# A change to a kernel

A Trainium2 kernel in raw Bass. Each change is traced through the code before it is run; then its result is given, and at the end why.

## The inputs

From the reference program:

~~~python
D_MODEL = 1024
BATCH = 1
SEQ = 128
DEPTH = 1
DEC_BATCH = 1
DEC_SEQ = 1024
PAST_LEN = 128
GRID_W = 64
MLA_HEADS = 4
MLA_NOPE = 128
MLA_ROPE = 64
MLA_QK = MLA_NOPE + MLA_ROPE
MLA_V = 128
Q_RANK = 512
KV_RANK = 256
ROPE_AXIS = MLA_ROPE // 2
ROPE_BASE = 10000.0
Q_BLOCK = 128
RET_HEADS = 4
RET_DK = 128
RET_DV = 128
RET_CHUNK = 128
IN_SIZES = (Q_RANK, KV_RANK, MLA_ROPE, RET_HEADS * RET_DK, RET_HEADS * RET_DK, RET_HEADS * RET_DV, RET_HEADS * RET_DV)
IN_DIM = Q_RANK + KV_RANK + MLA_ROPE + 2 * RET_HEADS * RET_DK + 2 * RET_HEADS * RET_DV
MIX_DIM = MLA_HEADS * MLA_V + RET_HEADS * RET_DV
PEER_HEADS = 8
PEER_QDIM = 256
PEER_HALF = PEER_QDIM // 2
N_KEYS = 128
N_EXPERTS = N_KEYS * N_KEYS
PEER_TOPK = 16
PEER_BLOCK = 128
EPS = 1e-6
kernel_name = "hybrid_mla_retention_peer_diffusion_step"
~~~

The reference program's inputs, by name, type and shape:

~~~text
x_prompt: float32 [1, 128, 1024]
x_sample: float32 [1, 1024, 1024]
c: float32 [1, 1024]
cache_ckv: float32 [1, 1, 128, 256]
cache_krope: float32 [1, 1, 128, 64]
state_ret: float32 [1, 1, 2, 4, 128, 128]
c_ctx: float32 [1024]
w_ada: float32 [1, 1024, 6144]
b_ada: float32 [1, 6144]
norm1_w: float32 [1, 1024]
w_in: float32 [1, 1024, 2880]
q_norm_w: float32 [1, 512]
w_uq: float32 [1, 512, 768]
kv_norm_w: float32 [1, 256]
w_ukv: float32 [1, 256, 1024]
q_head_norm_w: float32 [1, 192]
k_head_norm_w: float32 [1, 192]
ret_decay_logit: float32 [1, 2, 4]
ret_gn_w: float32 [1, 512]
w_out: float32 [1, 1024, 1024]
norm2_w: float32 [1, 1024]
w_pq: float32 [1, 1024, 2048]
sub_keys1: float32 [1, 128, 128]
sub_keys2: float32 [1, 128, 128]
u_table: float32 [1, 16384, 1024]
v_table: float32 [1, 16384, 1024]
~~~

## The kernel

This version passes the check below. Parts that the changes do not touch are left out, as marked.

~~~python
import itertools
import numpy as np
import concourse.bass as bass
from concourse import mybir
from contextlib import ExitStack
F32 = mybir.dt.float32
F32R = mybir.dt.float32r
U16 = mybir.dt.uint16
U32 = mybir.dt.uint32
BF16 = mybir.dt.bfloat16
F16 = mybir.dt.float16
ALU = mybir.AluOpType
ACT = mybir.ActivationFunctionType
AX = mybir.AxisListType
P = 128
D = 1024
KD = D // P
# ... lines 18 to 34 left out
SUMS = sum(n * w for n, w in SUM_ROWS)
# ... lines 36 to 38 left out
SPARSE = 3
# ... lines 40 to 64 left out
def column_constants():
    p = np.arange(P, dtype=np.float32)
    cols = np.stack([p + 1, P - p, P - 1 - p, p, np.full(P, EPS, np.float32), np.full(P, P, np.float32)], 1)
    widths = np.concatenate([np.full(n, w) for n, w in SUM_ROWS])
    starts = np.concatenate([[0], np.cumsum(widths)[:-1]])
    return np.concatenate([cols, np.tile(starts, (P, 1))], 1).astype(np.float32)
def rope_constants():
# ... lines 72 to 76 left out
    for axis, pos in enumerate((t // GRID_W, t % GRID_W)):
        ang = pos.astype(np.float32)[:, None] * freqs
        cos, sin = np.cos(ang).astype(np.float32), np.sin(ang).astype(np.float32)
        at = axis * 2 * nf
        out[1:TILES, :, 0, at:at + 2 * nf] = np.concatenate([cos, cos], 1).reshape(8, P, 2 * nf)
        out[1:TILES, :, 1, at:at + 2 * nf] = np.concatenate([-sin, sin], 1).reshape(8, P, 2 * nf)
    return np.ascontiguousarray(out.transpose(1, 0, 2, 3))
class Links:
    def __init__(self, eng, sem):
        self.eng, self.sem, self.base, self.n = eng, sem, 0, 0
    def at(self, base):
# ... lines 88 to 108 left out
def hold_clock(nc, keep, bank, n):
    for _ in range(n):
        nc.tensor.matmul(bank, keep.ident, keep.grid[:].rearrange("p a c -> p (a c)"), start=True, stop=True)
# ... lines 112 to 114 left out
    def sb(self, name, shape, dt=F32):
        return self.stack.enter_context(self.nc.sbuf_tensor(name, shape, dt))
    def ps(self, name, shape, dt=F32):
        return self.stack.enter_context(self.nc.psum_tensor(name, shape, dt))
def stage_modulation(nc, sem, m, keep, a):
    CHUNKS, ORDER = 12, (1, 0, 4, 3, 2, 5)
# ... lines 121 to 157 left out
    KP = KD // 4
    at = lambda c: ORDER[c // 2] * D + c % 2 * 512
    with nc.Block() as block:
        @block.sync
        def _(sp):
            def load(u):
                wait_count(sp, ada_lo_full, u - DEPTH + 1)
                c, q = divmod(u, QUARTERS)
                sp.dma_start(wada[u % DEPTH][:], wv[:, q * KU:(q + 1) * KU, at(c):at(c) + 512]).then_inc(raw_in[u % DEPTH], 16)
# ... lines 167 to 188 left out
        def _(pool):
            for q in range(4):
                part, raw = slice(q * KP, (q + 1) * KP), keep.w_raw[q % 2]
                pool.wait_ge(keep.w_in_in[q % 2], q // 2 * 16 + 16)
                pool.sem_inc(waited, 1)
                nc.gpsimd.tensor_copy(keep.w_hi[0][:, part, :], raw[:]).then_inc(first_hi, 1)
                pool.wait_ge(first_hi, q + 1)
                nc.gpsimd.tensor_sub(keep.w_lo[0][:, part, :], raw[:], keep.w_hi[0][:, part, :].bitcast(F32)).then_inc(first_split, 1)
# ... lines 197 to 240 left out
        def _(dve):
# ... lines 242 to 269 left out
            def biased(c):
# ... lines 271 to 273 left out
                nc.vector.tensor_add(mrow[c % 3], prow[0:4, c % 2, :], bias[:, at(c):at(c) + 512]).then_inc(rows_done, 1)
# ... lines 275 to 313 left out
        def _(act):
# ... lines 315 to 325 left out
            def squares(t):
                act.wait_ge(x_in[t], 16)
                nc.scalar.activation(hT[:].rearrange("p k c -> p (k c)"), xt[t], ACT.Square, accum_out=st[t][:, 0:1]).then_inc(ss, 1)
                act.wait_ge(ss, t + 1)
                nc.scalar.activation(st[t][:, 1:2], st[t][:, 0:1], ACT.Sqrt, scale=1.0 / D, bias=keep.cols[:, 4:5]).then_inc(rms, 1)
# ... lines 331 to 339 left out
            def gates(c):
                part, half = c // 2 - 4, slice(c % 2 * 512, c % 2 * 512 + 512)
                act.wait_ge(gate_full, c - 7)
                act.wait_ge(xn_full, 2)
                nc.scalar.activation(gate_rows[:, part, half], pgate[0:2, c % 2, :], ACT.Copy).then_inc(gate_kept, 1)
                if c % 2:
                    act.wait_ge(gate_kept, c - 7)
                    act.dma_start(keep.gate_dram[part], gate_rows[:, part]).then_inc(keep.gate_out, 16)
            for u in range(UNITS):
# ... lines 349 to 355 left out
                if u == 7:
                    squares(0)
                    squares(1)
# ... lines 359 to 368 left out
def stage_project(nc, sem, m, keep, a):
    CHUNKS, PARTS = IN_DIM // CHUNK, 4
    KP = KD // PARTS
# ... lines 372 to 406 left out
    with nc.Block() as block:
# ... lines 408 to 442 left out
        def _(pool):
            def split(c, s):
# ... lines 445 to 449 left out
                for q in range(PARTS):
                    part, raw = slice(q * KP, (q + 1) * KP), keep.w_raw[q % 2]
                    pool.wait_ge(keep.w_in_in[q % 2], c * (PARTS // 2 * 16) + (q // 2 * 16 + 16))
                    pool.sem_inc(waited, 1)
                    nc.gpsimd.tensor_copy(w_hi[s][:, part, :], raw[:]).then_inc(whi_full, 1)
                    pool.wait_ge(whi_full, c * PARTS + q + 1)
                    nc.gpsimd.tensor_sub(w_lo[s][:, part, :], raw[:], w_hi[s][:, part, :].bitcast(F32)).then_inc(w_full, 1)
            chunks(pool, split)
        @block.scalar
        def _(act):
            act.sem_inc(z_read, 3)
            def squares(t):
                s = t % 2
                act.wait_ge(x_in[s], t // 2 * 16)
                nc.scalar.activation(h_hi[t][:].rearrange("p k c -> p (k c)"), xt[s][:], ACT.Square, accum_out=st[s][:, 0:1]).then_inc(ss_done, 1)
                act.wait_ge(ss_done, t + 1)
                nc.scalar.activation(st[s][:, 1:2], st[s][:, 0:1], ACT.Sqrt, scale=1.0 / D, bias=keep.cols[:, 4:5]).then_inc(rms_done, 1)
# ... lines 467 to 476 left out
            def evict(c, t):
                act.wait_ge(z_full, (c + 1) * TILES + t + 1)
                bank = pz[t % 3]
                if isinstance(c, int) and c < 2:
                    nc.scalar.activation(keep.z1[:, t, c * CHUNK:(c + 1) * CHUNK], bank[:, 0:CHUNK], ACT.Copy).then_inc(z_read, 1)
                    return
                if isinstance(c, int):
                    nc.scalar.activation(keep.z1[:, t, 2 * CHUNK:Z_ATT], bank[:, 0:CHUNK - CUT], ACT.Copy)
                    wait_count(act, z_out[t % 3], t // 3 * 16)
                    nc.scalar.activation(zs[t % 3][:, 0:CUT], bank[:, CHUNK - CUT:CHUNK], ACT.Copy).then_inc(z_read, 1)
# ... lines 487 to 490 left out
                nc.scalar.activation(zs[t % 3][:], bank[:, 0:CHUNK], ACT.Copy).then_inc(z_read, 1)
# ... lines 492 to 496 left out
            for full in (ss_done, rms_done, mod_full):
                act.sem_inc(full, FIRST)
            squares(FIRST)
            for t in range(TILES):
                if t >= FIRST:
                    if t + 1 < TILES:
                        squares(t + 1)
# ... lines 504 to 517 left out
        def _(dve):
# ... lines 519 to 525 left out
            for full in (rstd_done, xn_full, hi_full, h_full):
                dve.sem_inc(full, FIRST)
# ... lines 528 to 571 left out
def stage_qkv(nc, named, m, keep, a):
# ... lines 573 to 614 left out
    with nc.Block() as block:
# ... lines 616 to 631 left out
        def _(pool):
# ... lines 633 to 651 left out
            for half in keep.q_halves:
                for b, other in enumerate((slice(ROPE, 2 * ROPE), slice(0, ROPE))):
                    last = nc.gpsimd.memset(half[other, 12 + b:16:2].bitcast(F32), 0.0)
# ... lines 655 to 660 left out
        def _(act):
# ... lines 662 to 706 left out
            def key_columns(t):
                cols = slice(t * P, (t + 1) * P)
# ... lines 709 to 718 left out
            def query_rest(t):
# ... lines 720 to 722 left out
                for b, own in enumerate((slice(0, ROPE), slice(ROPE, 2 * ROPE))):
# ... lines 724 to 744 left out
        def _(dve):
# ... lines 746 to 786 left out
            def query_low(t):
# ... lines 788 to 790 left out
                half = keep.q_halves[t % 2]
                nc.vector.tensor_sub(half[:, 4:8], pf[0][:], half[:, 0:4].bitcast(F32)).then_inc(qn_lo_kept, 1)
            def heads(t):
# ... lines 794 to 827 left out
                cols = slice(t * P, (t + 1) * P)
# ... lines 829 to 853 left out
        def _(pe):
# ... lines 855 to 875 left out
            def query(t):
# ... lines 877 to 880 left out
                for b in range(2):
                    cols = slice(b * 2 * QK, (b + 1) * 2 * QK)
# ... lines 883 to 938 left out
def stage_attention(nc, sem, m, keep, a):
# ... lines 940 to 963 left out
    late = lambda n: sum(whole(x) for x in range(n + 1))
# ... lines 965 to 967 left out
    with nc.Block() as block:
# ... lines 969 to 986 left out
        def _(pe):
            def scores(n, cuts):
# ... lines 989 to 995 left out
                for b in cuts:
# ... lines 997 to 999 left out
                    out, at = ps_s[n % 2][:, b, 0:width], first_key(n) * P + b * CUT3
                    keys = slice(at, at + width)
# ... lines 1002 to 1068 left out
        def _(dve):
# ... lines 1070 to 1080 left out
            def scaled(n):
                t, h = order[n]
                dve.wait_ge(rec_done, n + 1)
                dve.wait_ge(o_full, n + 1)
                nc.vector.tensor_scalar(keep.mix[:, t, h * P:(h + 1) * P], ps_o, sst[n % HEADS][:, 3:4], None, ALU.mult).then_inc(o_read, 1)
# ... lines 1086 to 1093 left out
            for n in range(N):
                maxima(n + 2)
                inverse(n)
                scaled(n)
                for p in range(len(pieces) * min(n, ENDS) // ENDS, len(pieces) * min(n + 1, ENDS) // ENDS):
                    turn_keys(p)
def key_pieces():
    done = (IN_DIM // CHUNK - 1) * EARLY_PIECES // 2
    return [(b, part) for b in range(N_KEYS // 4) for part in range(2 if b < done else 0, KD // PIECE)]
def turned_piece(nc, rows, raw):
    return nc.vector.transpose(rows.rearrange("p f k (r e) -> p e k f r", e=4), raw.rearrange("p e k (c f) -> p e k f c", f=4))
def wait_count(eng, sem, count):
    if not isinstance(count, int) or count > 0:
        eng.wait_ge(sem, count)
def stage_retention(nc, sem, m, keep, a):
# ... lines 1109 to 1159 left out
    with nc.Block() as block:
# ... lines 1161 to 1238 left out
        def _(pe):
# ... lines 1240 to 1273 left out
            def result(t):
# ... lines 1275 to 1284 left out
                for h in range(HEADS):
                    v = slice(h * P, (h + 1) * P)
# ... lines 1287 to 1368 left out
        def _(dve):
# ... lines 1370 to 1372 left out
            def chain(n):
# ... lines 1374 to 1376 left out
                for h in range(HEADS):
                    v = slice(h * P, (h + 1) * P)
# ... lines 1379 to 1398 left out
            def state(t):
# ... lines 1400 to 1408 left out
                for h in range(HEADS):
                    v = slice(h * P, (h + 1) * P)
                    last = nc.vector.scalar_tensor_tensor(out=s_f[:, v], in0=s_f[:, v], scalar=keep.cdec[:, h:h + 1],
                                                          in1=bank_s[:, h, :], op0=ALU.mult, op1=ALU.add)
                last.then_inc(sf_next, 1)
            def turn(t):
                if t < 0:
                    masked(0)
                    return
                dve.wait_ge(o_full, t + 1)
                wait_count(dve, var_full, t)
                for h in range(HEADS):
                    last = nc.vector.bn_stats(stats[:, h, :], bank_o[t % BANKS][:, h, :])
                last.then_inc(stats_full, 1)
                state(t)
                masked(t + 1)
                dve.wait_ge(stats_full, t + 1)
                wait_count(dve, on_full, t - 1)
                dve.sem_inc(waited, 1)
                for h in range(HEADS):
                    last = nc.vector.bn_aggr(mv[t % 2][:, h, :], stats[:, h, :])
                last.then_inc(var_full, 1)
                normalised(t - 1)
            def normalised(t):
                if t < 0:
                    return
                dve.wait_ge(std_full, t + 1)
                nc.vector.reciprocal(rs[:, 1, :], rs[:, 0, :]).then_inc(rec_full, 1)
                dve.wait_ge(rec_full, t + 1)
                wait_count(dve, mix_done, t)
                for h in range(HEADS):
                    last = nc.vector.tensor_scalar(on[:, h, :], bank_o[t % BANKS][:, h, :], mv[t % 2][:, h, 0:1], rs[:, 1, h:h + 1], ALU.subtract, ALU.mult)
                last.then_inc(on_full, 1)
                dve.wait_ge(on_full, t + 1)
                dve.wait_ge(sg_full, t * 2 + 2)
                nc.vector.tensor_mul(keep.mix[:, t, HV:2 * HV], on[:].rearrange("p h c -> p (h c)"), sg[t % GATES][:]).then_inc(mix_done, 1)
            order(chain, early, turn)
            normalised(TILES - 1)
            dve.wait_ge(mix_done, TILES)
# ... lines 1448 to 1454 stand in the diff
    sc = keep.mix[:, 2:4].rearrange("p t (g k) -> p (t g) k", k=P)
    xn, hs, mT, x1, small = keep.mix[:, 4], turned_place(5), turned_place(6), keep.mix[:, 7], keep.mix[:, 8]
    st = m.sb("st2", [P, 3])
    wc_lo, hs_hi, hs_lo = m.sb("wc_lo", [P, KD, G // 2, P], F32R), m.sb("hs_hi", [P, KD, P], F32R), m.sb("hs_lo", [P, KD, P], F32R)
    top = small[:, 0:G * TOPK].rearrange("p (g k) -> p g k", g=G)
    idx = m.sb("idx", [P, G, TOPK], U32)
    idxf = m.sb("idxf", [P, G, TOPK], F16)
    best = small[:, G * TOPK:G * TOPK + PAIRS].rearrange("p (h k) -> p h k", h=PEER_HEADS)
    selab = small[:, G * TOPK + PAIRS:G * TOPK + 3 * PAIRS].bitcast(U32).rearrange("p (a h k) -> p a h k", a=2, h=PEER_HEADS)
    sel, column = selab[:, 0], selab[:, 1]
    fifteen, fifteen_full = m.sb("fifteen", [P, 1], U32), sem("fifteen_full")
    mask = m.sb("column_mask", [P, PEER_HEADS, TOPK], U32)
    step1 = m.sb("step1", [P, PEER_HEADS, TOPK], F16)
    selabf = m.sb("sel_abf", [P, 2, PAIRS], F16)
    marks = m.sb("marks", [P, 2, TOPK, PAIRS], F16)
    pairs = small[:, G * TOPK + 3 * PAIRS:G * TOPK + 6 * PAIRS].rearrange("p (a h k) -> p a h k", a=3, h=PEER_HEADS)
    sums = m.sb("sums", [P, 2, PEER_HEADS])
    pT = m.ps("pT2", [P, KD, P])
    po = m.ps("po", [P, 2, 512])
# ... lines 1474 to 1480 stand in the diff
    hs_hi_full, hs_lo_full, wc_hi_full = sem("hs_hi_full"), sem("hs_lo_full"), sem("wc_hi_full")
    cand = whole(sc)[:, 0:PEER_HEADS * SUMS].rearrange("p (h c) -> p h c", h=PEER_HEADS)
    hot = keep.mix[:, 0:2, :].rearrange("p t c -> p (t c)").bitcast(F16).rearrange("p (s c x) -> p s c x", s=2, c=TOPK)
    READ = 3
    RAWS, ROWS, FIRST_PIECES = 3, 2, 9
    pieces = key_pieces()[-LATE_PIECES:]
    turned_at = lambda x: x.rearrange("p (e k c) -> p e k c", e=4, k=PIECE)
    raws = [turned_at(keep.pairsT[:].rearrange("p r t -> p (r t)")[:, i * D:(i + 1) * D]) for i in range(RAWS)]
    rows = [turned_at(marks[:, i].rearrange("p c x -> p (c x)").bitcast(F32)) for i in range(ROWS)]
    uT = a["uT"].rearrange("(m a) p k i -> m (a p) k i", a=4).rearrange("m (x e) k i -> m x e k i", e=4)
    u_rows = keep.u_rows.rearrange("(m x f) (k d) -> m x f k d", x=P, f=4, k=KD)
    piece_of = lambda src, p: src[pieces[p][0]][:, :, pieces[p][1] * PIECE:(pieces[p][1] + 1) * PIECE]
    u_in, row_out = [sem(f"late_keys_in{i}") for i in range(RAWS)], [sem(f"late_keys_out{i}") for i in range(ROWS)]
    turned, marks_full = sem("late_keys_turned"), sem("marks_full")
    sk_in, wp_in = sem("sk_in"), [sem(f"wp_in{i}") for i in range(PLACES)]
    wc_full, wc_read_a, wc_read_d = sem("wc_full"), sem("wc_read_a"), sem("wc_read_d")
    mx_full, mt_full, mT_full, mT_copied, po_full, x_in, x1_full, x1_out, ss, rms, rec, xn_full = (
        sem(x) for x in ("mx_full", "mt_full", "mT_full", "mT_copied", "po_full", "xt2_in", "x1_full", "x1_out", "ss2", "rms2", "rec2", "xn2_full"))
    ht_full, hs_full, h2_out, psc_full, sc_full, dve_t, e_in, e_out, pairs_full, pt_full, pairs_read, gated, idxf_full, step_full, hot_full, picked = (
        sem(x) for x in ("ht_full", "hs_full", "h2_out", "psc_full", "sc_full", "topk_dve", "e_in", "e_out",
                         "pairs_full", "pairsT_full", "pairs_read", "gated", "idxf_full", "step_full", "hot_full", "picked"))
    waited = sem("sort_waited")
    group = slice(DENSE_AT, DENSE_AT + GROUP * P)
    upper_full, lower_full = sem("shares_upper"), sem("shares_lower")
    LINKS, LATE, SPLIT = 20, 6, 4
    psc_half, sc_half = sem("psc_half"), sem("sc_half")
    last_tile = lambda t: isinstance(t, int) and t == TILES - 1
    GT, U_RING, ACT_RING = GROUP * P, 3, 4
    spare = w_out[:].rearrange("p k d -> p (k d)")
    h_late = spare[:, 0:KD * GT].rearrange("p (k t) -> p k t", k=KD)
    u_late = [spare[:, KD * GT + i * D:KD * GT + (i + 1) * D].rearrange("p (k c) -> p k c", k=KD) for i in range(U_RING)]
    act_late = [spare[:, KD * GT + U_RING * D + i * GT:KD * GT + U_RING * D + (i + 1) * GT] for i in range(ACT_RING)]
    h_late_in, u_late_in = sem("h_late_in"), [sem(f"u_late_in{i}") for i in range(U_RING)]
    late_full, late_gelu, late_out = sem("late_full"), sem("late_gelu"), [sem(f"late_out{i}") for i in range(ACT_RING)]
    xv = a["x"].rearrange("(t p) d -> t p d", p=P)
    wpv = a["w_pqT"].rearrange("(g p) d -> g p d", p=P)
    with nc.Block() as block:
        @block.sync
# ... lines 1519 to 1527 stand in the diff
                if not (isinstance(t, int) and t == 0):
                    sp.wait_ge(x1_out, t * 16)
                    sp.wait_ge(xn_full, t)
                    sp.sem_inc(waited, 1)
                    sp.dma_start(x1[:], xv[t]).then_inc(x_in, 16)
                sp.wait_ge(x1_full, t + 1)
                sp.dma_start(keep.x1_dram[t], x1[:]).then_inc(x1_out, 16)
                sp.wait_ge(hs_full, t + 1)
                sp.dma_start(keep.h2_dram[:, :, bass.ds(t * P, P)], hs[:]).then_inc(h2_out, 16)
            tile(0)
            with sp.Fori(1, TILES) as t:
                tile(t)
            sp.wait_ge(x1_out, 16 * TILES)
            sp.wait_ge(po_full, TILES)
            def load_late(i):
                wait_count(sp, late_full, i - U_RING + 1)
                sp.dma_start(u_late[i % U_RING], a["uT"][N_KEYS - AHEAD + i]).then_inc(u_late_in[i % U_RING], 16)
            for i in range(U_RING):
                load_late(i)
            sp.wait_ge(h2_out, 16 * TILES)
            sp.dma_start(h_late, keep.h2_dram[:, :, T - GT:T]).then_inc(h_late_in, 16)
            for i in range(U_RING, AHEAD_SORTED):
                load_late(i)
            for i in range(ACT_RING):
                sp.wait_ge(late_out[i], 16 * len(range(i, AHEAD_SORTED, ACT_RING)))
        def in_turns(eng, columns, scores, before, sort):
            before()
            def turn(t, projects=True, transposes=True, sorts=True):
                columns(t, projects, transposes)
                scores(t)
                if sorts:
                    sort(t - 1)
            turn(0, sorts=False)
            for t in range(1, READ):
                turn(t)
            with eng.Fori(READ, TILES - 2) as t:
                turn(t)
# ... lines 1565 to 1568 left out
        def _(pool):
# ... lines 1570 to 1596 left out
            def lower_h(t):
                pool.wait_ge(hs_hi_full, t + 1)
                nc.gpsimd.tensor_sub(hs_lo[:], hs[:], hs_hi[:].bitcast(F32)).then_inc(hs_lo_full, 1)
# ... lines 1600 to 1643 left out
            nc.gpsimd.tensor_sub(keep.parts[:, 1, 0:GT], keep.rest, keep.parts[:, 0, 0:GT]).then_inc(lower_full, 1)
            pool.wait_ge(lower_full, 1)
        @block.tensor
        def _(pe):
            pe.sem_inc(pt_full, 1)
            def transpose_mix(t):
                if isinstance(t, int) and t < SPILLED:
                    pe.wait_ge(mx_full, t + 1)
                else:
                    pe.wait_ge(mx_in, (t - SPILLED) * 16 + 16)
                rows = keep.mix[:, 0, D // 2:D] if isinstance(t, int) and t == 0 else mx[:]
                if isinstance(t, int) and t == 1:
                    pe.wait_ge(mT_full, 1)
                elif not (isinstance(t, int) and t == 0):
                    pe.wait_ge(hs_full, t - 1)
                    pe.wait_ge(pairs_read, t - 1)
                for k in range(KH):
                    last = nc.tensor.transpose(pT[:, KH + k, :], rows[:, k * P:(k + 1) * P], keep.ident)
                last.then_inc(mt_full, 1)
            def project(t):
                pe.wait_ge(mT_full, t + 1)
                if isinstance(t, int) and t < SPILLED:
                    pe.wait_ge(mT_copied, t + 1)
                else:
                    pe.wait_ge(mT_in, (t - SPILLED) * 16 + 16)
                wait_count(pe, gated, t)
                for half in range(2):
                    for k in range(KD):
                        last = nc.tensor.matmul(po[:, half, :], mT[:, k, :], w_out[:, k, half * 512:(half + 1) * 512], start=k == 0, stop=k == KD - 1)
                last.then_inc(po_full, 1)
            def transpose_h(t):
                pe.wait_ge(xn_full, t + 1)
                pe.wait_ge(mT_full, min(t + 2, TILES) if isinstance(t, int) else t + 2)
                wait_count(pe, pairs_read, t)
                for k in range(KD):
                    last = nc.tensor.transpose(pT[:, k, :], xn[:, k * P:(k + 1) * P], keep.ident)
                last.then_inc(ht_full, 1)
# ... lines 1681 to 1687 stand in the diff
                for b in banks:
                    groups = slice(4 * b - SPLIT_G, 4 * b - SPLIT_G + 4)
                    for k in range(KD):
                        nc.tensor.matmul(psc[:, 4 * b:4 * b + 4, :], hs_hi[:, k, :], wc_hi[:, k, groups, :], start=k == 0, stop=False)
                        nc.tensor.matmul(psc[:, 4 * b:4 * b + 4, :], hs_hi[:, k, :], wc_lo[:, k, groups, :], start=False, stop=False)
                pe.wait_ge(hs_lo_full, t + 1)
                for b in banks:
                    groups = slice(4 * b - SPLIT_G, 4 * b - SPLIT_G + 4)
                    for k in range(KD):
                        last = nc.tensor.matmul(psc[:, 4 * b:4 * b + 4, :], hs_lo[:, k, :], wc_hi[:, k, groups, :], start=False, stop=k == KD - 1)
                return last
            def pairs_to_columns(t):
                pe.wait_ge(pairs_full, t + 1)
                pe.wait_ge(hs_full, min(t + READ + 1, TILES) if isinstance(t, int) else t + (READ + 1))
                pe.wait_ge(pairs_read, t + READ)
                for n in range(3):
                    last = nc.tensor.transpose(pT[:, n, :], pairs[:, n].rearrange("p h k -> p (h k)"), keep.ident)
                last.then_inc(pt_full, 1)
            def before():
                pe.wait_ge(keep.w_out_in, 32)
                transpose_mix(0)
                project(0)
                transpose_mix(1)
# ... lines 1711 to 1717 stand in the diff
                        if before_n >= G:
                            pe.wait_ge(wc_read_d, G // 2 + before_n - G + 1)
                        elif before_n >= 0:
# ... lines 1721 to 1727 stand in the diff
                pe.wait_ge(wc_read_d, G // 2 + G)
            def columns(t, projects, transposes):
                transpose_h(t)
                if projects:
                    project(t + 1)
                if not isinstance(t, int) or t >= READ:
                    pairs_to_columns(t - READ)
                pe.wait_ge(hs_full, t + 1)
                wait_count(pe, sc_full, t)
                half = scores(t, (0, 1))
                if last_tile(t):
                    half.then_inc(psc_half, 1)
                if transposes:
                    transpose_mix(t + 2)
                split_scores(t, (2, 3)).then_inc(psc_full, 1)
            def down_late(i):
                pe.wait_ge(h_late_in, 16)
                pe.wait_ge(u_late_in[i % U_RING], i // U_RING * 16 + 16)
                pe.wait_ge(gated, TILES)
                wait_count(pe, late_gelu, i - 1)
                for k in range(KD):
                    last = nc.tensor.matmul(po[:, i % 2, 0:GT], u_late[i % U_RING][:, k, :], h_late[:, k, :], start=k == 0, stop=k == KD - 1)
                last.then_inc(late_full, 1)
            in_turns(pe, columns, lambda t: None, before, lambda t: None)
            pairs_to_columns(TILES - 3)
            for i in range(0, 5):
                down_late(i)
            pairs_to_columns(TILES - 2)
            for i in range(5, AHEAD_SORTED):
                down_late(i)
            pairs_to_columns(TILES - 1)
        @block.scalar
        def _(act):
            def mix_columns(t):
                act.wait_ge(mt_full, t + 1)
                wait_count(act, po_full, t)
                nc.scalar.activation(mT[:, KH:KD, :], pT[:, KH:KD, :], ACT.Copy).then_inc(mT_full, 1)
            def squares(t):
                act.wait_ge(x1_full, t + 1)
                nc.scalar.activation(xn[:], x1[:], ACT.Square, accum_out=st[:, 0:1]).then_inc(ss, 1)
                act.wait_ge(ss, t + 1)
                nc.scalar.activation(st[:, 1:2], st[:, 0:1], ACT.Sqrt, scale=1.0 / D, bias=keep.cols[:, 4:5]).then_inc(rms, 1)
            def scaled(t):
                act.wait_ge(rec, t + 1)
                nc.scalar.activation(xn[:], x1[:], ACT.Copy, scale=st[:, 2:3]).then_inc(xn_full, 1)
            def modulated(t):
                act.wait_ge(ht_full, t + 1)
                wait_count(act, h2_out, t * 16)
                wait_count(act, psc_full, t)
                c = 0 if isinstance(t, int) and t == 0 else 1
                for k in range(KD):
                    last = nc.scalar.activation(hs[:, k, :], pT[:, k, :], ACT.Identity, scale=keep.mod[:, 2, c, k:k + 1], bias=keep.mod[:, 3, c, k:k + 1])
                last.then_inc(hs_full, 1)
                act.wait_ge(hs_full, t + 1)
                nc.scalar.activation(hs_hi[:], hs[:], ACT.Copy).then_inc(hs_hi_full, 1)
            def keep_scores(t):
                if last_tile(t):
                    act.wait_ge(psc_half, 1)
                    act.wait_ge(e_in, t + 1)
                    nc.scalar.activation(sc[:, 0:G // 2], psc[:, 0:G // 2], ACT.Copy).then_inc(sc_half, 1)
                    act.wait_ge(psc_full, t + 1)
                    nc.scalar.activation(sc[:, G // 2:G], psc[:, G // 2:G], ACT.Copy).then_inc(sc_full, 1)
                    return
                act.wait_ge(psc_full, t + 1)
                wait_count(act, e_in, t + 1)
                nc.scalar.activation(sc[:], psc[:], ACT.Copy).then_inc(sc_full, 1)
            def exps(t):
                act.wait_ge(e_in, t + 2)
                act.wait_ge(pt_full, t + 1)
                nc.scalar.activation(pairs[:, 2], best[:], ACT.Exp).then_inc(e_out, 1)
            def keep_pairs(t):
                act.wait_ge(pt_full, t + 2)
                nc.scalar.activation(keep.pairsT[:, :, bass.ds(t * P, P)], pT[:, 0:3, :], ACT.Copy).then_inc(pairs_read, 1)
            def before():
                mix_columns(0)
                mix_columns(1)
                squares(0)
                scaled(0)
                for n in [*range(0, G, 2), *range(G, 2 * G)]:
                    act.wait_ge(wc_full, n + 1)
                    whole_or_hi, full = (wc, wc_read_a) if n < G else (wc_hi, wc_hi_full)
                    nc.scalar.activation(whole_or_hi[:, (n % 2) * 4:(n % 2) * 4 + 4, n // 2 % SPLIT_G, :], psc[:, 4 * (n % 4):4 * (n % 4) + 4, :], ACT.Copy).then_inc(full, 1)
            def columns(t, projects, transposes):
                modulated(t)
                if not isinstance(t, int) or t >= READ:
                    keep_pairs(t - READ)
                if not isinstance(t, int) or t >= 2:
                    exps(t - 2)
                if isinstance(t, int) and t == 2:
                    act.wait_ge(turned, LATE_PIECES)
                if projects:
                    squares(t + 1)
                if transposes:
                    mix_columns(t + 2)
                if projects:
                    scaled(t + 1)
            act.sem_inc(pairs_read, READ)
            in_turns(act, columns, keep_scores, before, lambda t: None)
            def gelu_late(i):
                act.wait_ge(late_full, i + 1)
                wait_count(act, late_out[i % ACT_RING], i // ACT_RING * 16)
                nc.scalar.activation(act_late[i % ACT_RING], po[:, i % 2, 0:GT], ACT.Gelu).then_inc(late_gelu, 1)
                act.wait_ge(late_gelu, i + 1)
                act.dma_start(keep.act_dram[i], act_late[i % ACT_RING]).then_inc(late_out[i % ACT_RING], 16)
            act.wait_ge(pairs_read, READ + 2 * GROUP)
            act.wait_ge(h2_out, 16 * TILES)
            nc.scalar.activation(keep.index[:, :, 0:GT], keep.pairsT[:, 0:2, group], ACT.Copy)
            nc.scalar.activation(keep.parts[:, 0, 0:GT], keep.pairsT[:, 2, group], ACT.Copy, scale=SHARE_UNIT)
            nc.scalar.activation(keep.rest, keep.pairsT[:, 2, group], ACT.Copy, scale=SHARE_UNIT).then_inc(upper_full, 1)
            keep_pairs(TILES - 3)
            exps(TILES - 2)
            for i in range(0, 5):
                gelu_late(i)
            keep_pairs(TILES - 2)
            gelu_late(5)
            exps(TILES - 1)
            for i in range(6, AHEAD_SORTED):
                gelu_late(i)
            keep_pairs(TILES - 1)
        @block.vector
        def _(dve):
            link = Links(dve, dve_t)
            def gated_rows(t):
# ... lines 1851 to 1854 left out
            def reciprocal_norm(t):
                dve.wait_ge(rms, t + 1)
                nc.vector.reciprocal(st[:, 2:3], st[:, 1:2]).then_inc(rec, 1)
            def first_sort(t):
                if last_tile(t):
                    dve.wait_ge(sc_half, 1)
                    dve.sem_inc(waited, 1)
                    sixteen_best(sc, sc, top, idx, range(0, G // 2))
                    dve.wait_ge(sc_full, t + 1)
                    dve.sem_inc(waited, 1)
                    sixteen_best(sc, sc, top, idx, range(G // 2, G))
                else:
                    dve.wait_ge(sc_full, t + 1)
                    dve.sem_inc(waited, 1)
                    sixteen_best(sc, sc, top, idx, range(G))
                dve.wait_ge(picked, t * 2 + 2)
                nc.vector.tensor_copy(idxf[:], idx[:]).then_inc(idxf_full, 1)
            def second_sort(t, projects):
                t4 = top[:].rearrange("p (h s) k -> p h s k", s=2)
                row = at = 0
                for n, wide in SUM_ROWS:
                    shape = [P, PEER_HEADS, n, wide]
                    last = nc.vector.tensor_tensor(cand[:, :, at:at + n * wide].rearrange("p h (a b) -> p h a b", b=wide), t4[:, :, 0, row:row + n].unsqueeze(3).to_broadcast(shape),
                                                   t4[:, :, 1, 0:wide].unsqueeze(2).to_broadcast(shape), ALU.add)
                    row, at = row + n, at + n * wide
# ... lines 1880 to 1896 left out
            def finish(t):
# ... lines 1898 to 1906 left out
                for half in (8, 4, 2):
                    link(nc.vector.tensor_add(hot[:, :, 0:half], hot[:, :, 0:half], hot[:, :, half:2 * half]))
                link(nc.vector.tensor_add(pairs[:, 0:2].rearrange("p s h k -> p s (h k)"), hot[:, :, 0], hot[:, :, 1]))
                dve.wait_ge(e_out, t + 1)
                link(nc.vector.reduce_sum(sums[:, 0, :], pairs[:, 2], AX.X))
                link(nc.vector.reciprocal(sums[:, 1, :], sums[:, 0, :]))
                nc.vector.tensor_tensor(pairs[:, 2], pairs[:, 2], sums[:, 1, :].unsqueeze(2).to_broadcast([P, PEER_HEADS, TOPK]), ALU.mult).then_inc(pairs_full, 1)
            def sixteen_best(x, rest, values, where, groups):
                for g in groups:
                    last = nc.vector.max(values[:, g, 0:8], x[:, g, :])
                link(last)
                dve.sem_inc(waited, 1)
                for g in groups:
                    nc.vector.max_index(where[:, g, 0:8], values[:, g, 0:8], x[:, g, :])
                for g in groups:
                    last = nc.vector.match_replace(rest[:, g, :], values[:, g, 0:8], x[:, g, :], NEG)
                link(last)
                dve.sem_inc(waited, 1)
                for g in groups:
                    last = nc.vector.max(values[:, g, 8:16], rest[:, g, :])
                link(last)
                dve.sem_inc(waited, 1)
                for g in groups:
                    last = nc.vector.max_index(where[:, g, 8:16], values[:, g, 8:16], rest[:, g, :])
                link(last)
            def sort(t, projects=True):
                first = isinstance(t, int) and t == 0
                link.at(0 if first else t * LINKS - LATE)
                first_sort(t)
                if not first:
                    finish(t - 1)
                second_sort(t, projects)
                if projects:
                    reciprocal_norm(t + 2)
                weights(t)
                assert link.n == LINKS - (LATE if first else 0) + (SPLIT if last_tile(t) else 0), link.n
            def turn_keys(p):
                dve.wait_ge(u_in[p % RAWS], p // RAWS * 16 + 16)
                wait_count(dve, row_out[p % ROWS], p // ROWS * 16)
                turned_piece(nc, rows[p % ROWS], raws[p % RAWS]).then_inc(turned, 1)
            nc.vector.memset(fifteen[:], TOPK - 1).then_inc(fifteen_full, 1)
            dve.wait_ge(fifteen_full, 1)
            gated_rows(0)
            reciprocal_norm(0)
            for n in [*range(1, G, 2), *range(G, 2 * G)]:
# ... lines 1952 to 1958 stand in the diff
                if n % 6 == 5:
                    turn_keys(n // 6)
            for p in range(2 * G // 6, FIRST_PIECES):
                turn_keys(p)
            gated_rows(1)
            reciprocal_norm(1)
            for p in range(FIRST_PIECES, LATE_PIECES):
                turn_keys(p)
            dve.wait_ge(mx_full, 2)
            dve.wait_ge(keep.mix_last, 16 * (TILES - KEPT))
            sort(0)
            with dve.Fori(1, TILES - 2) as t:
                sort(t)
            sort(TILES - 2, False)
            sort(TILES - 1, False)
            link.at(TILES * LINKS - LATE + SPLIT)
            finish(TILES - 1)
class WeightSteps:
    B, IN = 4, 2
    SETS = B // IN
    STEPS = GROUP * P // B
    PER_BLOCK = BLOCK // B
    LEAD = 2
    def __init__(self, nc, sem, m, keep, iota):
        B = self.B
        self.nc, self.keep = nc, keep
        self.hot_i = [m.sb(f"hot_i{i}", [P, self.SETS, N_KEYS, self.IN], F16) for i in range(2)]
        self.hot_j = [m.sb(f"hot_j{i}", [P, self.SETS, N_KEYS, self.IN], F16) for i in range(2)]
        self.hot_w = [[m.sb(f"hot_w{i}{k}", [P, self.SETS, N_KEYS, self.IN], F16) for k in range(2)] for i in range(2)]
        self.iota = iota.rearrange("p (k b) -> p k b", b=self.IN)
        self.wt = m.sb("wt", [P, 2, N_KEYS, BLOCK])
        self.iota_full, self.equal_full, self.hot_full, self.pw_full, self.pw_read, self.wt_free, self.stored, self.stored_next = (
            sem("weights_" + x) for x in ("iota_full", "equal_full", "hot_full", "pw_full", "pw_read", "wt_free", "stored", "stored_next"))
    def keys(self, dve):
        src = self.keep.grid[:, C_IOTA, :].unsqueeze(2).to_broadcast([P, N_KEYS, self.IN])
        self.nc.vector.tensor_copy(self.iota, src).then_inc(self.iota_full, 1)
        dve.wait_ge(self.iota_full, 1)
    def vector(self, dve, n, s):
        nc, keep = self.nc, self.keep
        shape = [P, self.SETS, N_KEYS, self.IN]
        column = lambda x: x[:, bass.ds(n * self.B, self.B)].rearrange("p (c b) -> p c b", b=self.IN).unsqueeze(2).to_broadcast(shape)
# ... lines 2000 to 2025 left out
def stage_experts(nc, sem, m, keep, a):
# ... lines 2027 to 2048 left out
    hs = [x1[s].rearrange("p (k c) -> p k c", k=KD) for s in range(SPARSE)]
    later, later_tokens = slice(GT, GROUPS * GT), slice(DENSE_AT + GT, T)
# ... lines 2051 to 2060 left out
    COLS_BEHIND, UV_BEHIND = (2, 4, 6), (7, 9, 11, 13)
    COLS_AT, SPLITS_AT, ROUNDED_AT = (17, 25, 34), (40, 48, 56, 64), (70, 75, 80, 85)
    HALVES_AT = (7, 11)
    H_PARTS = [slice(2 * i, 2 * i + 2) for i in range(len(ROUNDED_AT))]
    H_BEHIND, ROWS_BEHIND = 11, 15
    W_BEHIND = (slice(0, 8), 18), (slice(8, 16), 19), (slice(16, 20), 20), (slice(20, 24), BLOCKS)
# ... lines 2067 to 2143 left out
        last = J // 2 - 1 - (AHEAD // 2 + 1 if g == GROUPS - 1 else 0)
# ... lines 2145 to 2150 left out
    with nc.Block() as block:
        @block.sync
        def _(sp):
# ... lines 2154 to 2171 left out
            for g in range(GROUPS):
                def first():
                    if g == 0:
                        asked = 1
                        for b in range(BLOCKS):
                            w.store(sp, b, w.stored)
                            if b in COLS_BEHIND:
                                s = COLS_BEHIND.index(b)
                                sp.dma_start(hs[s], keep.h2_dram[:, :, s * P:(s + 1) * P]).then_inc(cols_in[s], 16)
                            elif b in UV_BEHIND:
                                s, part = divmod(UV_BEHIND.index(b), 2)
                                if part == 0:
# ... lines 2184 to 2195 left out
            for i in range(GROUP):
                for full, cols in ((left_full, slice(0, 512)), (right_full, slice(512, D))):
                    sp.wait_ge(full, i + 1)
# ... lines 2199 to 2204 left out
        def _(act):
# ... lines 2206 to 2210 left out
            def halves_of_later(part):
                if part == 0:
# ... lines 2213 to 2219 left out
            def rounded_h(part):
                act.wait_ge(h_in, 16 * (H_PARTS.index(part) + 1))
                nc.scalar.activation(h_hi[:, part, :], h_lo[:, part, :].bitcast(F32), ACT.Copy).then_inc(h_hi_full, 1)
# ... lines 2223 to 2265 left out
            for n in range(w.STEPS):
# ... lines 2267 to 2271 left out
                if n in SPLITS_AT:
                    at = SPLITS_AT.index(n)
                    (split, split_v)[at % 2](at // 2, at // 2, at // 2)
# ... lines 2275 to 2289 left out
        def _(pool):
# ... lines 2291 to 2296 left out
            def gather(g, j, paced=lambda s: None):
                n = g * J + j
                for s in range(SPARSE):
                    paced(s)
                    wait_count(pool, rows_used, (n - SLOTS) * SPARSE + s + 1)
                    at = bass.IndirectOffsetOnAxis(ap=keep.experts[:, s, j:j + 1].bitcast(U32), axis=0)
                    pool.indirect_dma_start(rows[s][n % SLOTS][:], None, (keep.u_rows, v_rows)[g], at).then_inc(rows_in[s][n % SLOTS], 16)
# ... lines 2304 to 2310 left out
            for i, part in enumerate(H_PARTS):
                pool.wait_ge(w.stored, 16 * (H_BEHIND + i))
                wait_count(pool, h_in, 16 * i)
                pool.dma_start(h_lo[:, part, :].bitcast(F32), keep.h2_dram[:, part, DENSE_AT:DENSE_AT + GT]).then_inc(h_in, 16)
# ... lines 2315 to 2362 left out
        def _(dve):
# ... lines 2364 to 2412 left out
            def dot(part):
                j, s = divmod(part, SPARSE)
# ... lines 2415 to 2418 left out
            def weighted_sum(part):
                j, s = divmod(part, SPARSE)
# ... lines 2421 to 2446 left out
            for g in range(GROUPS):
                def rest(j):
# ... lines 2449 to 2451 left out
                    if early_v(g * J + j + 2):
                        split_v(g * J + j + 2, j % 2)
                        remainder(*behind)
                        for part in parts:
                            sparse(part)
# ... lines 2457 to 2460 left out
                    for part in parts:
                        sparse(part)
                        if part == parts[0]:
# ... lines 2464 to 2491 left out
            for i in range(GROUP):
                dve.wait_ge(x1_in[i], 16 * GROUPS)
                for half in range(2):
                    dve.wait_ge(y_tile, ((GROUPS - 1) * GROUP + i) * 2 + half + 1)
                    cols = slice(half * 512, (half + 1) * 512)
                    nc.vector.tensor_mul(y[i][:, cols], p_y[i][:, half, :], gate[:, 1, cols]).then_inc((y_left, y_right)[half], 1)
# ... lines 2498 to 2500 left out
        def _(pe):
# ... lines 2502 to 2509 left out
            def token_rows(s):
                pe.wait_ge(cols_in[s], 16)
                wait_count(pe, cols_read, s)
                for k in range(KD):
                    last = nc.tensor.transpose(p_h[:, k * P:(k + 1) * P], hs[s][:, k, :], keep.ident)
# ... lines 2515 to 2535 left out
            for g in range(GROUPS):
# ... lines 2537 to 2548 left out
                def up(n, j, s):
# ... lines 2550 to 2558 left out
                    def product(i, part, vv, begin, stop):
                        for half in range(2):
                            last = nc.tensor.matmul(p_y[i][:, half, :], part[s][:, i * P:(i + 1) * P], vv[:, half * 512:(half + 1) * 512],
                                                    start=begin, stop=stop)
                        return last
                    if end:
                        pe.wait_ge(glo_full, n + 1)
                        for i in range(GROUP):
                            for half in range(2):
                                cols = slice(half * 512, (half + 1) * 512)
                                for part, vv in ((g_hi, hi), (g_hi, lo), (g_lo, hi)):
                                    last = nc.tensor.matmul(p_y[i][:, half, :], part[s][:, i * P:(i + 1) * P], vv[:, cols], start=False, stop=part is g_lo)
# ... lines 2571 to 2702 left out
~~~

## The check

Each version is built for the chip and then run in the instruction-level simulator with its race detector on. The run must end, and the outputs must be finite and agree with the reference within bounds. A version can fail by a data race, a semaphore race, a deadlock, NaN or inf, wrong values, a read of memory that it has not written, or a refusal by the build. The simulator fills memory that was never written with NaN and refuses most reads of bytes that still belong to an earlier tile.

## Change 1, to the kernel above

~~~diff
--- before.py
+++ after.py
@@ -1448,7 +1448,7 @@
 def stage_scores(nc, sem, m, keep, a):
     G = 2 * PEER_HEADS
     w_out = keep.w_out
-    wc, wc_hi = m.sb("wc", [P, KD, G // 2, P]), m.sb("wc_hi", [P, KD, G // 2, P], F32R)
+    wc, wc_hi = m.sb("wc", [P, G // 2, KD, P]), m.sb("wc_hi", [P, KD, G // 2, P], F32R)
     KH = KD // 2
     mx = m.sb("mx", [P, D // 2])
     turned_place = lambda t: keep.mix[:, t].rearrange("p (k c) -> p k c", k=KD)
@@ -1474,7 +1474,13 @@
     psc = m.ps("psc", [P, G, P])
     whole = lambda x: x[:].rearrange("p a k -> p (a k)")
     wp = [whole(sc)[:, 0:D], whole(sc)[:, D:2 * D], whole(hs), small]
+    AHEAD_PLACES = 4
+    wp[2:2] = [wc[:, 4 + i].rearrange("p k c -> p (k c)") for i in range(AHEAD_PLACES)]
     PLACES = len(wp)
+    lasting = [0, 1, *range(2 + AHEAD_PLACES, PLACES)]
+    wp_place = lambda g: g if g < PLACES else lasting[(g - PLACES) % len(lasting)]
+    wp_uses = lambda g: sum(wp_place(x) == wp_place(g) for x in range(g + 1))
+    wp_before = lambda g: max(x for x in range(g) if wp_place(x) == wp_place(g))
     skT = whole(idx).bitcast(F32).rearrange("p (a k) -> p a k", a=2)
     SPLIT_G = G // 2
     mx_in, mT_in = sem("mx_in"), sem("mT_in")
@@ -1519,9 +1525,10 @@
         def _(sp):
             sp.dma_start(skT, a["keysT"]).then_inc(sk_in, 16)
             for g in range(G):
-                wait_count(sp, wc_full, 2 * (g - PLACES + 1))
-                sp.dma_start(wp[g % PLACES], wpv[g]).then_inc(wp_in[g % PLACES], 16)
-                if g == 1:
+                if g >= PLACES:
+                    sp.wait_ge(wc_full, 2 * wp_before(g) + 2)
+                sp.dma_start(wp[wp_place(g)], wpv[g]).then_inc(wp_in[wp_place(g)], 16)
+                if g == 1 + AHEAD_PLACES:
                     sp.wait_ge(keep.mix_last, 16 * (TILES - KEPT))
                     sp.dma_start(x1[:], xv[0]).then_inc(x_in, 16)
             def tile(t):
@@ -1681,7 +1688,7 @@
             def scores(t, banks):
                 for b in banks:
                     for k in range(KD):
-                        last = nc.tensor.matmul(psc[:, 4 * b:4 * b + 4, :], hs[:, k, :], wc[:, k, 4 * b:4 * b + 4, :], start=k == 0, stop=k == KD - 1)
+                        last = nc.tensor.matmul(psc[:, 4 * b:4 * b + 4, :], hs[:, k, :], wc[:, 4 * b:4 * b + 4, k, :], start=k == 0, stop=k == KD - 1)
                 return last
             def split_scores(t, banks):
                 pe.wait_ge(hs_hi_full, t + 1)
@@ -1711,7 +1718,7 @@
                 pe.wait_ge(sk_in, 16)
                 n = 0
                 for g in range(G):
-                    pe.wait_ge(wp_in[g % PLACES], 16 * (g // PLACES + 1))
+                    pe.wait_ge(wp_in[wp_place(g)], 16 * wp_uses(g))
                     for half in range(2):
                         bank = psc[:, 4 * (n % 4):4 * (n % 4) + 4, :]
                         before_n = n - 4
@@ -1721,7 +1728,7 @@
                             pe.wait_ge(wc_read_a if n % 2 == 0 else wc_read_d, before_n // 2 + 1)
                         for k in range(4):
                             at = (half * 4 + k) * P
-                            last = nc.tensor.matmul(bank[:, k, :], wp[g % PLACES][:, at:at + P], skT[:, g % 2, :], start=True, stop=True)
+                            last = nc.tensor.matmul(bank[:, k, :], wp[wp_place(g)][:, at:at + P], skT[:, g % 2, :], start=True, stop=True)
                         last.then_inc(wc_full, 1)
                         n += 1
                 pe.wait_ge(wc_read_a, G // 2)
@@ -1952,7 +1959,7 @@
                 bank, half, g = psc[:, 4 * (n % 4):4 * (n % 4) + 4, :], (n % 2) * 4, n // 2
                 if n < G:
                     dve.wait_ge(wc_full, n + 1)
-                    nc.vector.tensor_copy(wc[:, half:half + 4, g, :], bank).then_inc(wc_read_d, 1)
+                    nc.vector.tensor_copy(wc[:, g, half:half + 4, :], bank).then_inc(wc_read_d, 1)
                 else:
                     dve.wait_ge(wc_hi_full, n - G + 1)
                     nc.vector.tensor_sub(wc_lo[:, half:half + 4, g - SPLIT_G, :], bank, wc_hi[:, half:half + 4, g - SPLIT_G, :].bitcast(F32)).then_inc(wc_read_d, 1)
~~~

### Trace

1. The hunks in order.
- Hunk 1: `wc` changes from `[P, KD, G // 2, P]` to `[P, G // 2, KD, P]`. KD = 1024/128 = 8 and G // 2 = 8, so both are [128, 8, 8, 128] with the same bytes; only the meaning of dims 1 and 2 swaps.
- Hunk 2: `wp` gains four places, rows `wc[:, 4]` to `wc[:, 7]`, at list positions 2 to 5. PLACES goes from 4 to 8, and `wp_in` gets four more semaphores. `lasting` = [0, 1, 6, 7]. `wp_place`, `wp_uses` and `wp_before` are new.
- Hunk 3: the SP loads use the new places and wait on `wc_full`; the `mix_last` wait moves from g = 1 to g = 5.
- Hunk 4: `scores` reads `wc[:, 4b:4b+4, k, :]`.
- Hunks 5 and 6: PE waits and operands use `wp_place(g)` and `wp_uses(g)`.
- Hunk 7: the DVE copy writes `wc[:, g, half:half + 4, :]`.

2. Places. For g = 0..7, `wp_place(g)` = g. Then g = 8, 9, 10, 11 give 0, 1, 6, 7, and g = 12..15 give 0, 1, 6, 7 again. At g = 8, `wp_before` = 0, so the wait is `wc_full` >= 2, which is both halves of g = 0 read. At g = 10 the place is 6, last used by g = 6, so the wait is 14. At g = 15 the place is 7, last used by g = 11, so the wait is 24. Each group gives two `wc_full` increments on PE, and matmuls complete in order, so each wait covers the previous reader.

3. Semaphore counts on `wp_in`. `wp_uses(2)` = 1, so 16; `wp_uses(8)` = 2, so 32; `wp_uses(15)` = 3, so 48. One load is in flight per place semaphore, since the next load to a place waits until PE has consumed the previous one. These counts agree.

4. Does the moved `mix_last` wait expose `keep.mix`? Places 0 and 1 are `sc` (mix rows 2 and 3), loaded before that wait, as earlier. Places 6 and 7 are `hs` (row 5) and `small` (row 8), loaded at g = 6 and 7, after the wait at g = 5. Before the change these were loaded at g = 2 and 3, after the wait at g = 1. The order is preserved, and places 2 to 5 lie outside `keep.mix`.

5. Are the raw weights in `wc[:, 4..7]` overwritten before PE reads them? Row 4 holds g = 2, read by PE steps n = 4 and 5. The DVE copy into row 4 is n = 9 (g = 4), behind `dve.wait_ge(wc_full, 10)`. Row 7 holds g = 5, read at n = 10 and 11; DVE n = 15 waits for 16. For the DVE writer the order holds.

6. Who else writes `wc`? The DVE loop covers n = 1, 3, ..., 15, the upper halves. The lower halves, n = 0, 2, ..., 14, come from ACT in `before`: `whole_or_hi, full = (wc, wc_read_a) if n < G else (wc_hi, wc_hi_full)`, followed by `nc.scalar.activation(whole_or_hi[:, (n % 2) * 4:(n % 2) * 4 + 4, n // 2 % SPLIT_G, :], ...)`. No hunk touches this line. It indexes [k half, group], right for `wc_hi`, whose layout did not change, and for the old `wc`.

7. Does the build catch it? For n = 8 the slice is `wc[:, 0:4, 4, :]`, shape [128, 4, 128], against the `psc` bank slice [128, 4, 128]. Both dims are 8 long, so nothing is out of bounds and the shapes match. It builds.

8. Where does ACT write now? For even n = 2g it writes rows 0..3 at k = g, instead of row g at k = 0..3. Across the loop that fills `wc[:, 0:4, 0:8, :]`. DVE fills `wc[:, g, 4:8, :]` for g = 0..7. They overlap in `wc[:, 0:4, 4:8, :]`. The block `wc[:, 4:8, 0:4, :]` gets neither and keeps the raw rows of `wpv[2..5]` from the DMA.

9. Are the overlapping writes ordered? ACT n = 8 writes `wc[:, 0:4, 4, :]` behind `act.wait_ge(wc_full, 9)`. DVE n = 5 (g = 2) writes `wc[:, 2, 4:8, :]` behind `wc_full` >= 6. Common bytes: `wc[:, 2, 4, :]`. PE step 8 has before_n = 4 and waits `wc_read_a` >= 3. PE step 7 has before_n = 3 and waits `wc_read_d` >= 2, which is DVE n = 1 and n = 3 only. The third DVE increment, from n = 5, is first required by PE step 9. So `wc_full` = 9 can arrive with DVE n = 5 still unfinished, and neither ACT nor DVE waits on the other.

10. Neighbouring pairs. DVE n = 7 (g = 3) writes `wc[:, 3, 4:8, :]`; it is required first by PE step 11, so it is unordered with ACT n = 8 and with ACT n = 10 (`wc[:, 0:4, 5, :]`). Besides, `turn_keys(0)` runs on DVE right after n = 5 and waits for a DMA, which delays n = 7. ACT n = 12 needs PE step 12, after step 11 demanded `wc_read_d` >= 4, so it follows n = 7. The race is therefore real for three pairs. The Trainium skill's overview says that engines run in parallel and are ordered only through semaphores, and that unsynced access to the same memory is a hazard.

11. Values, whatever the order. `scores` for b = 0 and 1 multiplies by `wc[:, 4b:4b+4, k, :]`. For group 5, k = 0 it reads raw `w_pqT` data instead of the combined weights; for group 0, k = 1 it reads what belongs to group 1, k = 0. Everything is finite because all bytes were written, so no NaN arises. Groups 0..7 of the scores are wrong, the sorted keys change and the outputs differ.

12. Other operands. `wc[:, 4b:4b+4, k, :]` as moving operand is a strided [128, 4, 128], 512 columns, legal; it steps only inside the partition. The DMA destination `wc[:, 4 + i]` is 1024 contiguous floats, equal to a `wpv` row. No fault there, and no cycle of waits appears.

13. Weighing. The stale ACT write line makes wrong values certain at the end of the run. Earlier, during the fold of the weights, the ACT and DVE writes to the same bytes of `wc` have no ordering, which a race detector would meet before outputs are compared. The forecast is a data race, with wrong values as the next candidate.

Verdict before the run: it fails with a data race (chance of passing: 2 in 100).

### Result

The version failed with a data race.

~~~text
RaceCondition: Single-core race (core 0)
WRITE(wc) without proper synchronization with prior op WRITE(wc) which is DVE instruction #847, but this WRITE is only synchronized with DVE instructions through #846.
Prior Instruction I-9577 : DVE TensorCopy wait:S[wc_full]>=6 out=[dt.float32@wc_set+2560:[[8192, 128], [1, 512]]] in=[dt.float32@psc_set+512:[[2048, 128], [1, 512]]]  update:S[wc_read_d]++1
Current Instruction I-9290 : ACT Activation wait:S[wc_full]>=9 out=[dt.float32@wc_set+512:[[8192, 128], [1024, 4], [1, 128]]] in=[dt.float32@psc_set:[[2048, 128], [1, 512]], 0, 1, 0] func=ActivationFunctionType.Copy  update:S[wc_read_a]++1
~~~

## Trying a fix

Steps 6 and 9 found it. DVE I-9577 (`wc_full`>=6, offset 2560 = 2*1024 + 4*128) is n = 5; ACT I-9290 (`wc_full`>=9, offset 512, step 1024) is n = 8. Only `wc` needs the swapped index in ACT's `before`; `wc_hi` keeps its layout.

~~~diff
--- before.py
+++ after.py
@@ -1813,6 +1813,7 @@
                 for n in [*range(0, G, 2), *range(G, 2 * G)]:
                     act.wait_ge(wc_full, n + 1)
-                    whole_or_hi, full = (wc, wc_read_a) if n < G else (wc_hi, wc_hi_full)
-                    nc.scalar.activation(whole_or_hi[:, (n % 2) * 4:(n % 2) * 4 + 4, n // 2 % SPLIT_G, :], psc[:, 4 * (n % 4):4 * (n % 4) + 4, :], ACT.Copy).then_inc(full, 1)
+                    half, g = slice((n % 2) * 4, (n % 2) * 4 + 4), n // 2 % SPLIT_G
+                    out, full = (wc[:, g, half, :], wc_read_a) if n < G else (wc_hi[:, half, g, :], wc_hi_full)
+                    nc.scalar.activation(out, psc[:, 4 * (n % 4):4 * (n % 4) + 4, :], ACT.Copy).then_inc(full, 1)
             def columns(t, projects, transposes):
                 modulated(t)
~~~

ACT now fills `wc[:, g, 0:4, :]` and DVE `wc[:, g, 4:8, :]`, disjoint and complete. Raw rows stay safe: row 4 is read at n = 4 and 5 and first overwritten at n = 8; row 7 is read by n = 11 and overwritten from n = 14. No count or space changes. The remaining risk is a hidden fault in the early loads into `wc`, whose bytes an earlier stage may have used; a barrier between blocks likely covers that. Chance of passing: 90 in 100.

The patched version passed the check.

The pass bears out the cause and the forecast: with only ACT's write re-indexed, the race is gone and the outputs agree with the reference; the patched version was not run on a chip. The patch cures the fault. It adds no wait, keeps the whole change and gives up no overlap. The forecast's barrier between blocks is a guess at left-out lines, and its worry about the early loads into `wc` did not come true.

## Why change 1 failed

The rule is that two engines' accesses to the same SBUF bytes, at least one of them a write, must be ordered by semaphore waits, which may run through a third engine; two engines' compute instructions need none where their SBUF bytes are disjoint. It is the message's own complaint and agrees with the Trainium skill's overview, cited in the trace. Before the change these two writers needed no order between them: ACT held k 0 to 3 and DVE k 4 to 7 of every group, so the writes were disjoint.

A chip would be harmed by the failing version (not run): by the code's indexing, `wc[:, 4:8, 0:4, :]` would keep raw `w_pqT` rows whatever the order of the two writers, and the overview calls unsynced concurrent access a real hazard.

The trace in hindsight. The trace's verdict was right. Step 6 decided it by finding the ACT line that no hunk touches, and step 9 named the very pair that the message prints. Step 10's count of three unordered pairs holds on recount: n = 5 with 8, and n = 7 with 8 and 10. The result settles that the race is met first. The two n = 7 pairs and the wrong values of steps 8 and 11 were not seen in a run. The patched version has neither.

To carry over. When a change swaps two dims of a shared buffer, find every writer and reader on every engine, including ones reached through an alias such as `whole_or_hi`; equal dim sizes let a stale index build and land on another engine's bytes.
